# A change to a kernel

A Trainium2 kernel in raw Bass. Each change is traced through the code before it is run; then its result is given, and at the end why.

## The inputs

From the reference program:

~~~python
D_MODEL = 2048
BATCH = 1
SEQ = 256
DEPTH = 1
N_MEM = 256
NORM_EPS = 1e-6
SSD_WIDTH = D_MODEL // 2
SSD_HEAD_DIM = 64
SSD_HEADS = SSD_WIDTH // SSD_HEAD_DIM
SSD_GROUPS = 2
SSD_HEADS_PER_GROUP = SSD_HEADS // SSD_GROUPS
SSD_STATE = 128
SSD_CONV = 4
SSD_CHUNK = 128
SSD_CONV_DIM = SSD_WIDTH + 2 * SSD_GROUPS * SSD_STATE
SSD_IN = SSD_WIDTH + SSD_CONV_DIM + SSD_HEADS
RWKV_WIDTH = D_MODEL - SSD_WIDTH
RWKV_HEAD_DIM = 64
RWKV_HEADS = RWKV_WIDTH // RWKV_HEAD_DIM
RWKV_DECAY_RANK = 96
RWKV_AAA_RANK = 96
RWKV_GATE_RANK = 256
RWKV_IN = 3 * RWKV_WIDTH + RWKV_DECAY_RANK + RWKV_AAA_RANK + RWKV_GATE_RANK
RWKV_LN_EPS = 64e-5
MIX_WIDTH = SSD_WIDTH + RWKV_WIDTH
D_IN = SSD_IN + RWKV_IN
XATTN_HEADS = 4
XATTN_HEAD_DIM = D_MODEL // XATTN_HEADS
D_FF = 4 * D_MODEL
GRID_W = 64
CTX_LEN = 256
D_MIX = D_MODEL
HEAD_DIM = 128
NA_WIDTH = D_MIX // 2
NA_HEADS = NA_WIDTH // HEAD_DIM
NA_KH = 8
NA_KW = 16
FN_WIDTH = D_MIX // 4
FN_GROUPS = 4
HY_ORDER = 2
HY_BANDS = 16
def setup_inputs(seed=0):
    out = dict(first_inputs(seed))
    for name, value in second_inputs(seed + 1).items():
        if name != "x":
            out[name + "_2"] = value
    return out
def setup_inputs(seed=0):
    import zlib
    import numpy as np
    out = dict(_drawn_inputs(seed))
    spreads = {}
    factors = {'norm_mix_g': 2.709,
     'ssd_conv_b': 6.753,
     'ssd_norm_g': 4.999,
     'rwkv_w2': 7.308,
     'rwkv_a0': 4.184,
     'rwkv_k_k': 4.581,
     'rwkv_k_a': 3.123,
     'rwkv_ln_w': 8.0,
     'rwkv_ln_b': 8.0,
     'norm_x_g': 8.0,
     'norm_mem_g': 8.0,
     'norm_ffn_g': 3.398,
     'final_norm_g': 2.852,
     'norm1_g_2': 8.0,
     'norm2_g_2': 21.844,
     'na_rpb_2': 64.0,
     'hy_conv_b_2': 40.078,
     'hy_b1_2': 7.274,
     'hy_b2_2': 8.0,
     'hy_freq_2': 8.0,
     'hy_bias_2': 8.0,
     'mix_norm_g_2': 35.392,
     'ffn_conv_b_2': 24.304,
     'final_norm_g_2': 20.679}
    for name, (base, spread) in spreads.items():
        noise = np.random.default_rng([zlib.crc32(name.encode()), seed]).standard_normal(out[name].shape)
        drawn = base * np.exp(spread * noise) if base else spread * noise
        out[name] = jnp.asarray(drawn.astype(out[name].dtype))
    for name, factor in factors.items():
        out[name] = (out[name] * factor).astype(out[name].dtype)
    return out
~~~

## The kernel

This version passes the check below. Parts that the changes do not touch are left out, as marked.

~~~python
from contextlib import ExitStack
import concourse.bass as bass
from concourse import mybir
F32 = mybir.dt.float32
F32R = mybir.dt.float32r
ACT = mybir.ActivationFunctionType
ALU = mybir.AluOpType
AX_X = mybir.AxisListType.X
ADD, SUB, MUL, MAX, MIN = ALU.add, ALU.subtract, ALU.mult, ALU.max, ALU.min
P = 128
T = 256
NR = 6
NH = 4
CS = 1024
# ... lines 15 to 31 left out
    out, at = {}, 0
# ... lines 33 to 38 left out
        self.sem, self.by, self.n, self.points, self.total = sem, by, 0, {}, 0
    def up(self, *points):
        self.n += self.by
        for point in points:
            self.points[point] = self.n
        return self.sem, self.by
    def at(self, *point):
        return self.sem, self.points.get(point[0] if len(point) == 1 else point, self.by)
    def now(self):
        return self.sem, self.n
# ... lines 49 to 69 left out
class Side:
# ... lines 71 to 83 left out
    def beside(self, product, every=1.0):
        for _ in product:
            self.due = min(self.due, 0.0) + every
            while self.due > 0 and self.parts:
                self.due -= self.step()
# ... lines 89 to 91 left out
    def rest(self):
        while self.parts:
            self.step()
# ... lines 95 to 97 left out
        for part in list(live):
# ... lines 99 to 103 left out
    for _ in range(n):
# ... lines 105 to 107 left out
def build(nc, A_, out):
    top = ExitStack()
    with top:
        counts = []
        def count(name, by=1):
            counts.append(Count(top.enter_context(nc.semaphore("s_" + name)), by))
# ... lines 114 to 116 left out
        def scope(side="left"):
            st = ExitStack()
            return st, lambda name, shape, dt=F32: st.enter_context(nc.sbuf_tensor(name, shape, dt, side=side))
        base, new = scope()
        PSUM = top.enter_context(nc.psum_tensor("psum", [P, 8, 512], F32))
        WRAW = [new(f"wraw{i}", [P, CS]) for i in range(NR)]
        WHI = [new(f"whi{i}", [P, CS], F32R) for i in range(NH)]
        WLO = [new(f"wlo{i}", [P, CS], F32R) for i in range(NH)]
# ... lines 125 to 127 left out
        MOD = new("mod", [P, 96, 2])
        GS = new("gs", [P, 3, 16])
        SF = new("sf", [P, 31, 2])
# ... lines 131 to 138 stand in the diff
        rm128 = M1[:, len(MATS1) * P:len(MATS1) * P + T]
        rm64 = M1[:, len(MATS1) * P + T:len(MATS1) * P + 2 * T]
        YS = new("ys", [P, 8, T])
        MO0 = new("mo_0", [P, CN])
        sx, new = scope()
# ... lines 144 to 146 left out
        sp, new = scope()
# ... lines 148 to 158 left out
        rk, new = scope("right")
        RK = new("rk", [P, 28, T + 1])
        sb, new = scope()
# ... lines 162 to 164 left out
        sc, new = scope()
# ... lines 166 to 181 left out
        sx, new = scope()
# ... lines 183 to 186 left out
        sx, new = scope()
# ... lines 188 to 201 left out
        mask = {n: M1C[:, i, 0:64] for i, n in enumerate(["eye"] + MATS1[1:])}
        sx.close()
        sm.close()
        rk.close()
# ... lines 206 to 213 stand in the diff
        AC2 = new("acc4b", [P, T])
        SQ2 = new("sq4", [P, 2, T])
        RS = new("rs4", [P, 2, T])
        SMX = new("sm4", [P, 8, 4])
        s5, new = scope()
        KX = new("kx", [P, 16, T])
        VX = new("vx", [P, 2, 2048])
        QT = new("qt", [P, 16, T])
        PT = TM[:, 4:8, :].rearrange("p (a m) t -> p a m t", a=2)
        s5.close()
        r1, new = scope("right")
        CH = new("chi", [P, 16, T], F32R)
        CL = new("clo", [P, 16, T], F32R)
        s5, new = scope()
        CX = new("cx", [P, 16, T])
        RB = new("rb", [P, 4, T])
# ... lines 230 to 233 left out
        s6, new = scope()
# ... lines 235 to 238 left out
        s6c, new = scope()
# ... lines 240 to 242 left out
        s7, new = scope()
# ... lines 244 to 250 left out
        s8, new = scope()
# ... lines 252 to 258 left out
        s9, new = scope()
# ... lines 260 to 267 left out
        s4, new = scope()
        TMA = new("tma", [P, 8, T])
# ... lines 270 to 277 stand in the diff
        CV = new("cv", [P, 2, T])
        UB = new("ub", [P, 4, T])
# ... lines 280 to 287 left out
        hi, lo, mm = count("hi"), count("lo"), count("mm")
        ev_a, ev_v = count("evac_act"), count("evac_dve")
        ada = Stage(count, "ada")
        fn, spt, ssd, mem, rw, mx = (Stage(count, n) for n in ("fnorm", "spec", "ssd", "mem", "rwkv", "mix"))
        res, xat, ctx, ff1, sn = (Stage(count, n) for n in ("res", "xattn", "ctx", "ffn1", "norm2"))
        inn, nat, hyn, fou, mgd, ff2 = (Stage(count, n) for n in ("inner", "na", "hyena", "fourier", "merged", "ffn2"))
        d_pk, d_mt, d_x0, d_m1, d_sel = (landing(n) for n in ("pk", "mt", "x0", "m1", "sel"))
        d_h1, d_h3, d_df0, d_spec, d_mem, d_w2, d_g2 = (landing(n) for n in ("h1", "h3", "df0", "spec", "mem", "w2", "g2"))
        d_stg = [landing("stg0"), landing("stg1")]
        d_xt, d_kx, d_cx, d_ms, d_df, d_fc, d_sp, d_out = (landing(n) for n in ("xt", "kx", "cx", "ms", "df", "fc", "sp", "out"))
# ... lines 298 to 315 stand in the diff
            PL[name] = plan("ada_w_2", 0, 16, cols(512 * a, 512 * b), (ada, 0))
            for n, (g, _, _, _) in enumerate(PL[name]):
                blocks_made[g] = ("ada", a + n)
                ADA[g] = a + n
        PL = {}
        plan_ada("ada0", 0, NA0)
        PL["in_ssd"] = plan("w_in", 0, 16, cols(0, 2560) + [(2560, 128)], ("a", 0))
        PL["in_rwkv"] = plan("w_in", 0, 16, cols(2576, 5648, 256) + [(5648, 224), (5840, 256)], ("a", 0))
        plan_ada("ada1", NA0, NA1)
# ... lines 325 to 348 stand in the diff
            return t[:, 0:m * n].rearrange("p (m n) -> p m n", n=n)
        def landed(e, i):
# ... lines 351 to 353 left out
        def product_done(e, name):
            e.wait_ge(*mm.at("chunk", final(name)))
        def tile_of(g, q):
            return PSUM[:, 2 * (g % 2) + q // 2, (q % 2) * T:(q % 2) * T + T]
        def banks_free(e, g):
            if g < 2:
                return
            by, n = blocks_made[g - 2]
            if by == "ada":
                e.wait_ge(*ada.a.at("mo", n))
                e.wait_ge(*ada.v.at("mod", n))
            elif by == "a":
                e.wait_ge(*ev_a.at("blk", g - 2))
            else:
                e.wait_ge(*ev_v.at("blk", g - 2))
        def split_hi(e, i):
            if i < len(chunks) and i not in plain:
                landed(e, i)
                if i >= NH:
                    e.wait_ge(*mm.at("chunk", i - NH))
                e.activation(view(WHI[i % NH], i), view(WRAW[i % NR], i), ACT.Copy).then_inc(*hi.up(i))
        def split_lo(e, i):
            if i < len(chunks) and i not in plain:
                e.wait_ge(*hi.at(i))
                if i >= NH:
                    e.wait_ge(*mm.at("chunk", i - NH))
                e.tensor_tensor(view(WLO[i % NH], i), view(WRAW[i % NR], i), view(WHI[i % NH], i).bitcast(F32),
                                SUB).then_inc(*lo.up(i))
# ... lines 382 to 403 stand in the diff
                for ci, (i, k0, m) in enumerate(ids):
                    e.wait_ge(*lo.at(i))
                    if bi == 0:
                        need(e, k0 + m - 1)
                    if k0 == 0:
                        banks_free(e, g)
                    nt = len(at) * len(pairs)
                    w_hi, w_lo = view(WHI[i % NH], i), view(WLO[i % NH], i)
                    for j, s in enumerate(at):
                        for r, (XH, XL) in enumerate(pairs):
                            q = j * len(pairs) + r
                            o = tile_of(g, q)
                            for kk in range(m):
                                k = k0 + kk
                                last = i == ids[-1][0] and kk == m - 1
                                e.matmul(o, w_hi[:, kk, s:s + 128], XH[:, k, :], start=k == 0 and q % 2 == 0, stop=False,
                                         skip_group_check=True)
                                e.matmul(o, w_hi[:, kk, s:s + 128], XL[:, k, :], start=False, stop=False, skip_group_check=True)
                                x = e.matmul(o, w_lo[:, kk, s:s + 128], XH[:, k, :], start=False, stop=last, skip_group_check=True)
                                ends = [("tile", g, t) for t in range(q - q % 2, q + 1)] if last and (q % 2 or q == nt - 1) else []
                                if kk == m - 1 and j == len(at) - 1 and r == len(pairs) - 1:
                                    ends.append(("chunk", i))
                                if ends:
                                    x.then_inc(*mm.up(*ends))
# ... lines 428 to 433 stand in the diff
                    e.wait_ge(*lo.at(i))
                    if bi == 0:
                        need(e, k0 + m - 1)
                    if k0 == 0:
                        banks_free(e, g)
                    w_hi, w_lo = view(WHI[i % NH], i), view(WLO[i % NH], i)
                    for r, (XH, XL, sl) in enumerate(lhs):
                        o = tok_tile(g, r, n)
                        for kk in range(m):
                            k = k0 + kk
                            last = i == ids[-1][0] and kk == m - 1
                            e.matmul(o, XH[:, k, sl], w_hi[:, kk, 0:n], start=k == 0 and r * n % 512 == 0, stop=False,
                                     skip_group_check=True)
                            e.matmul(o, XL[:, k, sl], w_hi[:, kk, 0:n], start=False, stop=False, skip_group_check=True)
                            x = e.matmul(o, XH[:, k, sl], w_lo[:, kk, 0:n], start=False, stop=last, skip_group_check=True)
                            per = 512 // n
                            ends = [("tile", g, t) for t in range(r - r % per, r + 1)] if last and r % per == per - 1 else []
# ... lines 451 to 457 left out
        def tok_stream(e, split, ahead, blocks, nr, evac=None):
# ... lines 459 to 475 left out
        def ada_p(e, name, mo):
# ... lines 477 to 483 left out
            for bi, (g, c0, n, ids) in enumerate(PL[name]):
                for ci, (i, k0, m) in enumerate(ids):
# ... lines 486 to 492 left out
                    if ci % 2:
# ... lines 494 to 497 left out
                        ends = [("chunk", i - 1), ("chunk", i)]
# ... lines 499 to 530 left out
        def norm_a(e, s, src, tmp, rs, n_eps, H, gain=None, shift=None, need=None):
# ... lines 532 to 576 left out
        def norm_p(e, s, tmp, need=None):
# ... lines 578 to 594 left out
        def norm_v(e, s, src, tmp, rs, H, L, gain, shift, free=None, gains=None):
# ... lines 596 to 1024 left out
        def half_g(e, hf):
            c0, p0 = 512 * hf, 4 * hf
# ... lines 1027 to 1129 left out
            e.tensor_tensor(KK[:, :, :], KK[:, :, :], RN, MUL).then_inc(*rw.v.up(("kk", hf)))
# ... lines 1131 to 1137 left out
            e.tensor_tensor(CC[:, :, :], CC[:, :, :], kq, MUL).then_inc(*rw.v.up(("kt", hf)))
# ... lines 1139 to 1497 left out
        def xv_evac_a(e, g, r, bi, n, what):
# ... lines 1499 to 1503 left out
            e.dma_start(VXD[:, r, 512 * bi:512 * bi + 512], s).then_inc(*d_stg[r].up("all"))
        def mixed_of(g):
            return YS[:, 4 * g:4 * g + 4, :] if g < 2 else UU(4 * g - 8, 4 * g - 4)
        def mix_a(e, g):
# ... lines 1508 to 1511 left out
            e.activation(HH[:, 4 * g:4 * g + 4, :], mixed_of(g), ACT.Copy).then_inc(*mx.a.up(("hi", g)))
        def mix_v(e, g):
            e.wait_ge(*mx.a.at("hi", g))
# ... lines 1515 to 1525 stand in the diff
                e.wait_ge(*res.g.at(key, name, t - 2))
            e.activation(acc if t == 0 else sq[:, t % 2, :], XT[:, t, :], ACT.Square,
                         scale=1.0 if gain is None else gain(t)).then_inc(*res.a.up((key, name, t)))
        def squares_g(e, name, t, acc, sq, key):
            if t:
                e.wait_ge(*res.a.at(key, name, t))
                if t > 1:
                    e.wait_ge(*res.g.at(key, name, t - 1))
                e.tensor_tensor(acc, acc, sq[:, t % 2, :], ADD).then_inc(*res.g.up((key, name, t)))
        def operand_a(e, name, t, gain):
            e.activation(GH[:, t, :], XT[:, t, :], ACT.Copy, scale=col(gain, t)).then_inc(*res.a.up(("hi", name, t)))
        def operand_v(e, name, t, gain):
            e.wait_ge(*res.a.at("hi", name, t))
            e.scalar_tensor_tensor(GL[:, t, :], XT[:, t, :], col(gain, t), GH[:, t, :].bitcast(F32), MUL,
                                   SUB).then_inc(*res.v.up(("lo", name, t)))
        def next_a(e, name, t, gain):
            squares_a(e, name, t, ACC[:, :], SQ2, "acc")
            operand_a(e, name, t, gain)
        def factor_p(e, name, acc, bank=4, key="acc"):
            e.wait_ge(*res.g.at(key, name, 15))
            e.matmul(PSUM[:, bank, 0:T], ones, acc, start=True, stop=True).then_inc(*res.p.up(("ss", key, name)))
# ... lines 1547 to 1602 left out
        def xhead_a(e, hd):
            if hd == 0:
                product_done(e, "out")
            for st in range(2):
# ... lines 1607 to 1611 left out
                e.activation(TM[:, u % 4, :], PSUM[:, 4, 0:T], ACT.Exp, bias=s[:, 1:2], scale=XSC,
                             accum_out=s[:, 2:3]).then_inc(*xat.a.up(("e", u)))
                yield
                e.wait_ge(*xat.p.at("pt", u))
                if hd > 1:
                    e.wait_ge(*xat.p.at("pv", 4 * (hd - 2) + 3))
                e.activation(PT[:, hd % 2, :, 128 * st:128 * st + 128], PSUM[:, 5, 0:256].rearrange("p (m s) -> p m s", m=2),
                             ACT.Copy).then_inc(*xat.a.up(("ptc", u)))
                yield
            for d in range(4):
                dt = 4 * hd + d
                e.wait_ge(*xat.p.at("pv", dt))
# ... lines 1624 to 1639 stand in the diff
                product_done(e, f"dn{i - 1}" if i else "xo")
            e.wait_ge(*ev_v.at("up", i, t))
            e.activation(r, r, ACT.Square).then_inc(*ff1.a.up())
            e.wait_ge(*ff1.a.now())
            e.activation(HH[:, t, :], r, ACT.Copy).then_inc(*ff1.a.up(("hi", i, t)))
        def up_post_v(e, i, t):
            e.wait_ge(*ff1.a.at("hi", i, t))
            e.tensor_tensor(HL[:, t, :], RB[:, t % 4, :], HH[:, t, :].bitcast(F32), SUB).then_inc(*ff1.v.up(("lo", i, t)))
# ... lines 1648 to 1895 left out
                e.tensor_tensor(GL[:, k:k + 4, :], Y2[:, k:k + 4, :], GH[:, k:k + 4, :].bitcast(F32), SUB).then_inc(*mgd.v.up(("lo", k)))
# ... lines 1897 to 2004 left out
        def second_v(e):
            factor_v(e, "out2", RSA[:, 0, :])
            e.wait_ge(*res.v.now())
# ... lines 2008 to 2010 left out
        def gate_evac_a(e, i, g, q, t, what):
            gt = 11 * i + t
            e.wait_ge(*mm.at("tile", g, q))
            before = conv_before(gt)
            if before is None:
# ... lines 2016 to 2022 stand in the diff
                return gt - 4
            return None if i == 0 else 11 * (i - 1) + (t + 8 if t < 3 else 7)
        def gate_post_v(e, i, t):
# ... lines 2026 to 2032 stand in the diff
            e.tensor_scalar(b, src[:, 2:T + 2], col("ff_cw", 88 + gt), None, MUL).then_inc(*ff2.v.up())
            e.wait_ge(*ff2.v.now())
            e.scalar_tensor_tensor(b, src[:, 1:T + 1], col("ff_cw", 44 + gt), b, MUL, ADD).then_inc(*ff2.v.up())
            e.wait_ge(*ff2.v.now())
            e.scalar_tensor_tensor(b, src[:, 0:T], col("ff_cw", gt), b, MUL, ADD).then_inc(*ff2.v.up(("conv", gt)))
        def gate_post_a(e, i, t):
            gt = 11 * i + t
            e.wait_ge(*ff2.v.at("conv", gt))
            if i:
                e.wait_ge(*ev_v.at("u", gt - 11))
# ... lines 2043 to 2051 stand in the diff
                product_done(e, f"dd{i - 1}")
            e.wait_ge(*ev_v.at("u", gt))
            e.activation(FH[:, t, :], UB[:, t % 4, :], ACT.Copy).then_inc(*ff2.a.up(("hi", gt)))
        def uu_post_v(e, i, t):
            gt = 11 * i + t
            e.wait_ge(*ff2.a.at("hi", gt))
            e.tensor_tensor(FL[:, t, :], UB[:, t % 4, :], FH[:, t, :].bitcast(F32), SUB).then_inc(*ff2.v.up(("lo", gt)))
        def sync(e):
            e.dma_start(PK[:, :], A_["pack"]).then_inc(*d_pk.up("all"))
            e.dma_start(MT[:, :], A_["mats"]).then_inc(*d_mt.up("all"))
# ... lines 2062 to 2072 left out
        def tensor(e):
# ... lines 2074 to 2089 left out
            side.beside(gemm_p(e, PL["xk"], [(HH, HL)], lambda e, k: e.wait_ge(*mem.v.at("lo", 3))), 1.25)
            side.beside(gemm_tok_p(e, PL["xv"], [(HH, HL, slice(0, 128)), (HH, HL, slice(128, 256))], lambda e, k: None), 1.25)
            side.upto("half0")
# ... lines 2093 to 2115 stand in the diff
            side.rest()
            e.wait_ge(*inn.v.at("lo", 3))
            e.wait_ge(*ctx.v.at("lo", 3))
            for _ in gemm_p(e, PL["k2"], [(GH, GL), (CH, CL)], lambda e, k: None):
# ... lines 2120 to 2129 left out
            def rest():
                yield from merged_p(e, 0, 8, 1024)
                yield from fourier_p(e)
                yield from merged_p(e, 8, 12, 512)
            nat.ended(e)
            side = Side(alternate(rest(), hyena_p(e)), merged_p(e, 12, 16, 512))
# ... lines 2136 to 2153 stand in the diff
            ada_first_v(e)
            split_lo(e, 0)
            split_lo(e, 1)
            side = Side(idle(5), norm_v(e, fn, X0, TM1, RS1[:, :], HH, HL, lambda j: col("norm_mix_g", j), None), spectrum_v(e))
# ... lines 2158 to 2182 left out
            e.wait_ge(*d_xt.at("all"))
            for _ in stream(e, split_lo, 2, PL["out"], lambda e, g, q, t, what: add_v(e, "out", g, q, t, what),
# ... lines 2185 to 2212 stand in the diff
            for i in range(4):
# ... lines 2214 to 2220 stand in the diff
            side.rest()
            for _ in stream(e, split_lo, 2, PL["k2"]):
# ... lines 2223 to 2231 left out
            def rest():
                yield from merged_v(e, 0, 8, 1024)
                yield from idle(8)
                yield from merged_v(e, 8, 12, 512)
# ... lines 2236 to 2242 left out
            for _ in stream(e, split_lo, 2, PL["out2"],
                            lambda e, g, q, t, what: add_v(e, "out2", g, q, t, what, lambda t: MOD[:, 32 + t, 0:1])):
                pass
            side = Side(second_v(e))
# ... lines 2247 to 2260 stand in the diff
            for j in range(16):
                x = e.scalar_tensor_tensor(XT[:, j, :], XT[:, j, :], col("final_g2", j), RSA[:, 0, :], MUL, MUL)
                if j % 4 == 3:
                    x.then_inc(*sn.v.up(("final", j)))
        def scalar(e):
# ... lines 2266 to 2268 left out
            side = Side(idle(5), norm_a(e, fn, X0, TM1, RS1[:, :], "eps6", HH, None, None, lambda e: e.wait_ge(*d_x0.at("all"))),
# ... lines 2270 to 2293 left out
            side.rest()
            mix_a(e, 3)
            rw.ended(e)
# ... lines 2297 to 2329 stand in the diff
            side.beside(ada_a(e, "ada3", MO1))
            side.rest()
# ... lines 2332 to 2343 left out
            def rest():
                yield from merged_a(e, 0, 8, 1024)
                yield from fourier_a(e)
                yield from merged_a(e, 8, 12, 512)
# ... lines 2348 to 2351 left out
            side.rest()
            mgd.ended(e)
            hyn.ended(e)
# ... lines 2355 to 2361 stand in the diff
            side.beside(ada_a(e, "ada5", MO3[:, :]))
            side.rest()
            for i in range(4):
# ... lines 2365 to 2378 stand in the diff
            ada_first_g(e)
            e.dma_start(X0[:, :, :], A_["x"]).then_inc(*d_x0.up("all"))
# ... lines 2381 to 2463 left out
def _layout(inp):
# ... lines 2465 to 2467 left out
    def cols(v, n=None):
        v = np.asarray(v).reshape(-1)
        return np.ascontiguousarray(v.reshape(-1, 128).T)
# ... lines 2471 to 2529 left out
    lo, hi = np.log(1e-2) / 1.5, np.log(1e-2) / 0.3
# ... lines 2531 to 2562 left out
~~~

## The check

Each version is built for the chip and then run in the instruction-level simulator with its race detector on. The run must end, and the outputs must be finite and agree with the reference within bounds. A version can fail by a data race, a semaphore race, a deadlock, NaN or inf, wrong values, a read of memory that it has not written, or a refusal by the build. The simulator fills memory that was never written with NaN and refuses most reads of bytes that still belong to an earlier tile.

## Change 1, to the kernel above

~~~diff
--- before.py
+++ after.py
@@ -131,8 +131,8 @@
         CB = new("comb", [P, 2])
         ident, ones, bones = (MT[:, i * P:(i + 1) * P] for i in range(3))
         s1, new = scope()
-        HH = new("h1hi", [P, 16, T], F32R)
-        HL = new("h1lo", [P, 16, T], F32R)
+        HX = new("h1", [P, 16, 2 * T], F32R)
+        HH, HL = HX[:, :, 0:T], HX[:, :, T:2 * T]
         sm, new = scope()
         M1 = new("m1", [P, len(MATS1) * P + 2 * T])
         m1 = {n: M1[:, i * P:(i + 1) * P] for i, n in enumerate(MATS1)}
@@ -206,8 +206,8 @@
         xt, new = scope("right")
         XT = new("xt", [P, 16, T])
         r0, new = scope("right")
-        GH = new("ghi", [P, 16, T], F32R)
-        GL = new("glo", [P, 16, T], F32R)
+        GX = new("g", [P, 16, 2 * T], F32R)
+        GH, GL = GX[:, :, 0:T], GX[:, :, T:2 * T]
         s4, new = scope()
         TM = new("tm4", [P, 8, T])
         ACC = new("acc4", [P, T])
@@ -270,8 +270,8 @@
         ACA = new("acca", [P, T])
         SQA = new("sqa", [P, 2, T])
         RSA = new("rsa", [P, 2, T])
-        FH = new("h2hi", [P, 11, T], F32R)
-        FL = new("h2lo", [P, 11, T], F32R)
+        FX = new("h2", [P, 11, 2 * T], F32R)
+        FH, FL = FX[:, :, 0:T], FX[:, :, T:2 * T]
         GA = new("ga", [P, 11, T])
         MO3 = new("mo_3", [P, CN])
         GP = new("gp", [P, 4, T + 2])
@@ -298,18 +298,23 @@
         d_bi = [landing("bi0"), landing("bi1")]
         fills = count("fills")
         chunks, blocks_made, ADA = [], [], {}
-        def plan(w, k0, kt, spans, by):
+        def plan(w, k0, kt, spans, by, together=1):
             made = []
-            for c0, n in spans:
-                ids = []
-                ck = min(CS // n, 4)
+            for group in [spans[:together]] + [[span] for span in spans[together:]]:
+                ck = min(CS // group[0][1], 4)
+                ids = [[] for _ in group]
                 for k in range(0, kt, ck):
                     m = min(ck, kt - k)
-                    ids.append((len(chunks), k, m))
-                    chunks.append((A_[w][(k0 + k) * P:(k0 + k + m) * P, c0:c0 + n].rearrange("(k p) n -> p k n", p=P), m, n))
-                made.append((len(blocks_made), c0, n, ids))
-                blocks_made.append(by)
+                    for (c0, n), mine in zip(group, ids):
+                        mine.append((len(chunks), k, m))
+                        chunks.append((A_[w][(k0 + k) * P:(k0 + k + m) * P, c0:c0 + n].rearrange("(k p) n -> p k n", p=P), m, n))
+                for (c0, n), mine in zip(group, ids):
+                    made.append((len(blocks_made), c0, n, mine))
+                    blocks_made.append(by)
             return made
+        def in_order(blocks):
+            return sorted((i, bi, ci, g, n, k0, m, ids) for bi, (g, c0, n, ids) in enumerate(blocks)
+                          for ci, (i, k0, m) in enumerate(ids))
         def cols(a, b, step=CN):
             return [(c, min(step, b - c)) for c in range(a, b, step)]
         def plan_ada(name, a, b):
@@ -325,24 +330,24 @@
         PL["xk"] = plan("xattn_wk", 0, 16, cols(0, 2048, 256), ("a", 0))
         PL["xv"] = plan("xattn_wv", 0, 16, cols(0, 2048), ("a", 0))
         plan_ada("ada2", NA1, NA2)
-        PL["out"] = plan("w_out", 0, 16, cols(0, 2048), ("v", 0))
-        PL["xq"] = plan("xattn_wq", 0, 16, cols(0, 2048), ("v", 0))
-        PL["xo"] = plan("xattn_wo", 0, 16, cols(0, 2048), ("v", 0))
+        PL["out"] = plan("w_out", 0, 16, cols(0, 2048, 256), ("v", 0))
+        PL["xq"] = plan("xattn_wq", 0, 16, cols(0, 2048, 256), ("v", 0))
+        PL["xo"] = plan("xattn_wo", 0, 16, cols(0, 2048, 256), ("v", 0), 2)
         for i in range(4):
-            PL[f"up{i}"] = plan("ffn_w1", 0, 16, cols(2048 * i, 2048 * i + 2048), ("v", 0))
-            PL[f"dn{i}"] = plan("ffn_w2", 16 * i, 16, cols(0, 2048), ("v", 0))
+            PL[f"up{i}"] = plan("ffn_w1", 0, 16, cols(2048 * i, 2048 * i + 2048, 256), ("v", 0))
+            PL[f"dn{i}"] = plan("ffn_w2", 16 * i, 16, cols(0, 2048, 256), ("v", 0))
         plan_ada("ada3", NA2, NA3)
         PL["k2"] = plan("w_in_2", 0, 16, cols(1024, 2048, 256), ("a", 0))
         PL["v2"] = plan("w_in_2", 0, 16, cols(2048, 3072, 256), ("a", 0))
         PL["q2"] = plan("w_in_2", 0, 16, cols(0, 1024), ("a", 0))
         PL["fh"] = plan("w_in_2", 0, 16, cols(3072, 5120), ("a", 0))
         plan_ada("ada4", NA3, NA4)
-        PL["out2"] = plan("w_out_2", 0, 16, cols(0, 2048), ("v", 0))
+        PL["out2"] = plan("w_out_2", 0, 16, cols(0, 2048, 256), ("v", 0))
         plan_ada("ada5", NA4, 24)
         for i in range(4):
-            PL[f"ga{i}"] = plan("ffn_w_up_2", 0, 16, cols(1408 * i, 1408 * i + 1408), ("a", 0))
-            PL[f"uu{i}"] = plan("ffn_w_up_2", 0, 16, cols(5632 + 1408 * i, 5632 + 1408 * i + 1408), ("v", 0))
-            PL[f"dd{i}"] = plan("ffn_w_down_2", 11 * i, 11, cols(0, 2048), ("v", 0))
+            PL[f"ga{i}"] = plan("ffn_w_up_2", 0, 16, cols(1408 * i, 1408 * i + 1408, 256), ("v", 0))
+            PL[f"uu{i}"] = plan("ffn_w_up_2", 0, 16, cols(5632 + 1408 * i, 5632 + 1408 * i + 1408, 256), ("v", 0))
+            PL[f"dd{i}"] = plan("ffn_w_down_2", 11 * i, 11, cols(0, 2048, 256), ("v", 0))
         plain = {i for n in range(6) for _, _, _, ids in PL[f"ada{n}"] for i, _, _ in ids}
         def view(t, i):
             _, m, n = chunks[i]
@@ -382,22 +387,22 @@
         def no_split(e, i):
             pass
         def stream(e, split, ahead, blocks, evac=None, post=None, carry=None, per=1):
-            before = 0
+            done = []
             t = 0
-            for bi, (g, c0, n, ids) in enumerate(blocks):
-                for ci, (i, k0, m) in enumerate(ids):
-                    split(e, i + ahead)
-                    if bi == 0 and carry:
-                        carry(e, ci)
-                    if bi and post and ci < before:
-                        post(e, t - before + ci)
-                    yield
-                nt = per * (2 if n == 224 else n // 128)
-                for q in range(nt):
-                    if evac:
-                        evac(e, g, q, t, "blk" if q == nt - 1 else "part")
-                    t += 1
-                before = nt
+            for i, bi, ci, g, n, k0, m, ids in in_order(blocks):
+                split(e, i + ahead)
+                if bi == 0 and carry:
+                    carry(e, ci)
+                if post and done:
+                    post(e, done.pop(0))
+                yield
+                if i == ids[-1][0]:
+                    nt = per * (2 if n == 224 else n // 128)
+                    for q in range(nt):
+                        if evac:
+                            evac(e, g, q, t, "blk" if q == nt - 1 else "part")
+                        done.append(t)
+                        t += 1
         def gemm_p(e, blocks, pairs, need, starts=None, carry=None):
             for bi, (g, c0, n, ids) in enumerate(blocks):
                 at = starts(n) if starts else [128 * j for j in range(n // 128)]
@@ -428,6 +433,35 @@
                     if bi == 0 and carry:
                         carry(e, ci)
                     yield
+        def gemm_wide_p(e, blocks, X, need, carry=None):
+            for i, bi, ci, g, n, k0, m, ids in in_order(blocks):
+                e.wait_ge(*lo.at(i))
+                if bi == 0:
+                    need(e, k0 + m - 1)
+                if k0 == 0:
+                    banks_free(e, g)
+                w_hi, w_lo = view(WHI[i % NH], i), view(WLO[i % NH], i)
+                for j in range(n // 128):
+                    s = 128 * j
+                    for kk in range(m):
+                        k = k0 + kk
+                        last = i == ids[-1][0] and kk == m - 1
+                        e.matmul(both_of(g, j), w_hi[:, kk, s:s + 128], X[:, k, :], start=k == 0, stop=False, skip_group_check=True)
+                        x = e.matmul(first_of(g, j), w_lo[:, kk, s:s + 128], X[:, k, 0:T], start=False, stop=last, skip_group_check=True)
+                    ends = [("tile", g, j)] if last else []
+                    if j == n // 128 - 1:
+                        ends.append(("chunk", i))
+                    if ends:
+                        x.then_inc(*mm.up(*ends))
+                if bi == 0 and carry:
+                    carry(e, ci)
+                yield
+        def both_of(g, q):
+            return PSUM[:, 2 * (g % 2) + q, :]
+        def first_of(g, q):
+            return PSUM[:, 2 * (g % 2) + q, 0:T]
+        def second_of(g, q):
+            return PSUM[:, 2 * (g % 2) + q, T:2 * T]
         def gemm_tok_p(e, blocks, lhs, need):
             for bi, (g, c0, n, ids) in enumerate(blocks):
                 for i, k0, m in ids:
@@ -1515,11 +1549,14 @@
             e.tensor_tensor(HL[:, 4 * g:4 * g + 4, :], mixed_of(g), HH[:, 4 * g:4 * g + 4, :].bitcast(F32), SUB).then_inc(*mx.v.up(("lo", g)))
         def add_v(e, name, g, q, t, what, scale=None):
             e.wait_ge(*mm.at("tile", g, q))
-            if scale is None:
-                x = e.tensor_tensor(XT[:, t, :], tile_of(g, q), XT[:, t, :], ADD)
-            else:
-                x = e.scalar_tensor_tensor(XT[:, t, :], tile_of(g, q), scale(t), XT[:, t, :], MUL, ADD)
-            x.then_inc(*ev_v.up((what, g), ("x", name, t)))
+            for n, half in enumerate((second_of(g, q), first_of(g, q))):
+                if n:
+                    e.wait_ge(*ev_v.now())
+                if scale is None:
+                    x = e.tensor_tensor(XT[:, t, :], half, XT[:, t, :], ADD)
+                else:
+                    x = e.scalar_tensor_tensor(XT[:, t, :], half, scale(t), XT[:, t, :], MUL, ADD)
+                x.then_inc(*(ev_v.up((what, g), ("x", name, t)) if n else ev_v.up()))
         def squares_a(e, name, t, acc, sq, key, gain=None):
             e.wait_ge(*ev_v.at("x", name, t))
             if t > 2:
@@ -1624,16 +1661,32 @@
                 e.activation(HH[:, dt, :], PSUM[:, 6 + d % 2, 0:T], ACT.Copy).then_inc(*xat.a.up(("oh", dt)))
                 yield
         def q_evac_v(e, g, q, t, what):
-            e.wait_ge(*mm.at("tile", g, q))
+            e.wait_ge(*ev_a.at("q", t))
+            e.tensor_tensor(QT[:, t, :], first_of(g, q), QT[:, t, :], ADD).then_inc(*ev_v.up((what, g)))
             if t == 0:
                 e.wait_ge(*res.v.at("rs", "out"))
-            e.tensor_tensor(QT[:, t, :], tile_of(g, q), RS[:, 0, :], MUL).then_inc(*ev_v.up((what, g), ("q", t)))
+            e.wait_ge(*ev_v.now())
+            e.tensor_tensor(QT[:, t, :], QT[:, t, :], RS[:, 0, :], MUL).then_inc(*ev_v.up(("q", t)))
+        def q_evac_a(e, g, q, t, what):
+            e.wait_ge(*mm.at("tile", g, q))
+            e.activation(QT[:, t, :], second_of(g, q), ACT.Copy).then_inc(*ev_a.up(("q", t)))
         def up_evac_v(e, i, g, q, t, what):
+            r = RB[:, t % 4, :]
+            e.wait_ge(*ev_a.at("up", i, t))
+            e.tensor_tensor(r, first_of(g, q), r, ADD).then_inc(*ev_v.up((what, g)))
+            if i == 0 and t == 0:
+                e.wait_ge(*res.v.at("rs", "xo"))
+            e.wait_ge(*ev_v.now())
+            e.scalar_tensor_tensor(r, r, 0.0, RS[:, 0, :], MAX, MUL).then_inc(*ev_v.up(("up", i, t)))
+        def up_evac_a(e, i, g, q, t, what):
             e.wait_ge(*mm.at("tile", g, q))
             if i == 0 and t == 0:
-                e.wait_ge(*res.v.at("rs", "xo"))
                 xat.ended(e)
-            e.scalar_tensor_tensor(RB[:, t % 4, :], tile_of(g, q), 0.0, RS[:, 0, :], MAX, MUL).then_inc(*ev_v.up((what, g), ("up", i, t)))
+            if t > 3:
+                e.wait_ge(*ff1.v.at("lo", i, t - 4))
+            elif i:
+                e.wait_ge(*ff1.v.at("lo", i - 1, 12 + t))
+            e.activation(RB[:, t % 4, :], second_of(g, q), ACT.Copy).then_inc(*ev_a.up(("up", i, t)))
         def up_post_a(e, i, t):
             r = RB[:, t % 4, :]
             if t == 0:
@@ -2016,7 +2069,12 @@
                 e.wait_ge(*fills.at("gpad"))
             else:
                 e.wait_ge(*ff2.v.at("conv", before))
-            e.activation(GP[:, t % 4, 1:T + 1], tile_of(g, q), ACT.Copy).then_inc(*ev_a.up((what, g), ("gate", gt)))
+            e.activation(GP[:, t % 4, 1:T + 1], second_of(g, q), ACT.Copy).then_inc(*ev_a.up(("gate", gt)))
+        def gate_evac_v(e, i, g, q, t, what):
+            gt = 11 * i + t
+            u = GP[:, t % 4, 1:T + 1]
+            e.wait_ge(*ev_a.at("gate", gt))
+            e.tensor_tensor(u, first_of(g, q), u, ADD).then_inc(*ev_v.up((what, g), ("gate", gt)))
         def conv_before(gt):
             i, t = gt // 11, gt % 11
             if t >= 4:
@@ -2026,7 +2084,7 @@
             gt = 11 * i + t
             b = CV[:, t % 2, :]
             src = GP[:, t % 4, :]
-            e.wait_ge(*ev_a.at("gate", gt))
+            e.wait_ge(*ev_v.at("gate", gt))
             before = gt - 2 if t > 1 else 11 * (i - 1) + (10 if t == 0 else 9) if i else None
             if before is not None:
                 e.wait_ge(*ff2.a.at("gelu", before))
@@ -2043,9 +2101,19 @@
             e.activation(GA[:, t, :], CV[:, t % 2, :], ACT.Gelu_apprx_tanh, bias=col("ff_cb", gt)).then_inc(*ff2.a.up(("gelu", gt)))
         def uu_evac_v(e, i, g, q, t, what):
             gt = 11 * i + t
+            u = UB[:, t % 4, :]
+            e.wait_ge(*ev_a.at("u", gt))
+            e.tensor_tensor(u, first_of(g, q), u, ADD).then_inc(*ev_v.up((what, g)))
+            e.wait_ge(*ev_v.now())
+            e.wait_ge(*ff2.a.at("gelu", gt))
+            e.tensor_tensor(u, u, GA[:, t, :], MUL).then_inc(*ev_v.up(("u", gt)))
+        def uu_evac_a(e, i, g, q, t, what):
+            gt = 11 * i + t
             e.wait_ge(*mm.at("tile", g, q))
-            e.wait_ge(*ff2.a.at("gelu", gt))
-            e.tensor_tensor(UB[:, t % 4, :], tile_of(g, q), GA[:, t, :], MUL).then_inc(*ev_v.up((what, g), ("u", gt)))
+            before = conv_before(gt)
+            if before is not None:
+                e.wait_ge(*ff2.v.at("lo", before))
+            e.activation(UB[:, t % 4, :], second_of(g, q), ACT.Copy).then_inc(*ev_a.up(("u", gt)))
         def uu_post_a(e, i, t):
             gt = 11 * i + t
             if t == 0 and i:
@@ -2093,23 +2161,23 @@
             side.beside(ada_p(e, "ada2", MO0[:, :]), 1.5)
             side.rest()
             e.wait_ge(*rw.a.end())
-            for _ in gemm_p(e, PL["out"], [(HH, HL)], lambda e, k: e.wait_ge(*mx.v.at("lo", k // 4))):
+            for _ in gemm_wide_p(e, PL["out"], HX, lambda e, k: e.wait_ge(*mx.v.at("lo", k // 4))):
                 pass
             side = Side()
             e.wait_ge(*rw.v.end())
             for b in range(4):
-                side.beside(gemm_p(e, PL["xq"][b:b + 1], [(GH, GL)], lambda e, k: None if b else e.wait_ge(*res.v.at("lo", "out", k)),
-                                   None, (lambda e, ci: ci == 5 and factor_p(e, "out", ACC[:, :])) if b == 0 else None), 1.4)
+                side.beside(gemm_wide_p(e, PL["xq"][2 * b:2 * b + 2], GX, lambda e, k: None if b else e.wait_ge(*res.v.at("lo", "out", k)),
+                                        (lambda e, ci: ci == 3 and factor_p(e, "out", ACC[:, :])) if b == 0 else None), 1.4)
                 side.parts.append(xhead_p(e, b))
-            side.beside(gemm_p(e, PL["xo"][0:1], [(HH, HL)], lambda e, k: e.wait_ge(*xat.v.at("o", 4 * (k // 4) + 3))), 2.0)
-            side.rest()
-            for _ in gemm_p(e, PL["xo"][1:], [(HH, HL)], lambda e, k: None):
+            side.beside(gemm_wide_p(e, PL["xo"][0:2], HX, lambda e, k: e.wait_ge(*xat.v.at("o", 4 * (k // 4) + 3))), 2.0)
+            side.rest()
+            for _ in gemm_wide_p(e, PL["xo"][2:], HX, lambda e, k: None):
                 pass
             side = Side(idle(6), norm_p(e, ctx, TM, lambda e: e.wait_ge(*res.a.at("rt", "xo"))))
             for i in range(4):
-                side.beside(gemm_p(e, PL[f"up{i}"], [(GH, GL)], lambda e, k: None if i else e.wait_ge(*res.v.at("lo", "xo", k)),
-                                   None, (lambda e, ci: ci == 5 and factor_p(e, "xo", ACC[:, :])) if i == 0 else None))
-                side.beside(gemm_p(e, PL[f"dn{i}"], [(HH, HL)], lambda e, k: e.wait_ge(*ff1.v.at("lo", i, k))))
+                side.beside(gemm_wide_p(e, PL[f"up{i}"], GX, lambda e, k: None if i else e.wait_ge(*res.v.at("lo", "xo", k)),
+                                        (lambda e, ci: ci == 3 and factor_p(e, "xo", ACC[:, :])) if i == 0 else None))
+                side.beside(gemm_wide_p(e, PL[f"dn{i}"], HX, lambda e, k: e.wait_ge(*ff1.v.at("lo", i, k))))
             side.rest()
             side = Side(inner_p(e))
             side.beside(ada_p(e, "ada3", MO1))
@@ -2136,18 +2204,18 @@
             side.beside(ada_p(e, "ada4", MO2[:, :]))
             side.rest()
             e.wait_ge(*mgd.a.at("rt", 12))
-            for _ in gemm_p(e, PL["out2"], [(GH, GL)], lambda e, k: e.wait_ge(*mgd.v.at("lo", 4 * (k // 4)))):
+            for _ in gemm_wide_p(e, PL["out2"], GX, lambda e, k: e.wait_ge(*mgd.v.at("lo", 4 * (k // 4)))):
                 pass
             side = Side(second_p(e))
             side.beside(ada_p(e, "ada5", MO3[:, :]))
             side.rest()
             e.wait_ge(*sn.v.at("lo", 3))
             for i in range(4):
-                for _ in gemm_p(e, PL[f"ga{i}"], [(GH, GL)], lambda e, k: None):
+                for _ in gemm_wide_p(e, PL[f"ga{i}"], GX, lambda e, k: None):
                     pass
-                for _ in gemm_p(e, PL[f"uu{i}"], [(GH, GL)], lambda e, k: None):
+                for _ in gemm_wide_p(e, PL[f"uu{i}"], GX, lambda e, k: None):
                     pass
-                for _ in gemm_p(e, PL[f"dd{i}"], [(FH, FL)], lambda e, k: e.wait_ge(*ff2.v.at("lo", 11 * i + k))):
+                for _ in gemm_wide_p(e, PL[f"dd{i}"], FX, lambda e, k: e.wait_ge(*ff2.v.at("lo", 11 * i + k))):
                     pass
             factor_p(e, "dd3", ACA[:, :])
         def vector(e):
@@ -2185,28 +2253,28 @@
                             lambda e, t: operand_v(e, "out", t, "norm_x_g")):
                 pass
             def out_carry(e, ci):
-                if ci < 4:
-                    operand_v(e, "out", 12 + ci, "norm_x_g")
-                if ci == 5:
+                if ci < 2:
+                    operand_v(e, "out", 14 + ci, "norm_x_g")
+                if ci == 3:
                     factor_v(e, "out", RS[:, 0, :])
             side = Side()
             for b in range(4):
-                side.beside(stream(e, split_lo, 2, PL["xq"][b:b + 1], lambda e, g, q, t, what: q_evac_v(e, g, q, 4 * b + t, what),
+                side.beside(stream(e, split_lo, 2, PL["xq"][2 * b:2 * b + 2], lambda e, g, q, t, what: q_evac_v(e, g, q, 4 * b + t, what),
                                    None, out_carry if b == 0 else None), 1.4)
                 side.parts.append(xhead_v(e, b))
-            side.beside(stream(e, split_lo, 2, PL["xo"][0:1], lambda e, g, q, t, what: add_v(e, "xo", g, q, t, what)), 2.0)
+            side.beside(stream(e, split_lo, 2, PL["xo"][0:2], lambda e, g, q, t, what: add_v(e, "xo", g, q, t, what)), 2.0)
             side.rest()
             product_done(e, "xq")
             def xo_first(e, ci):
                 if ci < 4:
                     operand_v(e, "xo", ci, "norm_ffn_g")
-            for _ in stream(e, split_lo, 2, PL["xo"][1:], lambda e, g, q, t, what: add_v(e, "xo", g, q, 4 + t, what),
+            for _ in stream(e, split_lo, 2, PL["xo"][2:], lambda e, g, q, t, what: add_v(e, "xo", g, q, 4 + t, what),
                             lambda e, t: operand_v(e, "xo", 4 + t, "norm_ffn_g"), xo_first):
                 pass
             def xo_carry(e, ci):
-                if ci < 4:
-                    operand_v(e, "xo", 12 + ci, "norm_ffn_g")
-                if ci == 5:
+                if ci < 2:
+                    operand_v(e, "xo", 14 + ci, "norm_ffn_g")
+                if ci == 3:
                     factor_v(e, "xo", RS[:, 0, :])
             side = Side(idle(6), norm_v(e, ctx, CX, TM, RS[:, 1, :], CH, CL, lambda j: GS[:, 0, j:j + 1],
                                         lambda j: MOD[:, j, 1:2], None, ctx_gains_v))
@@ -2214,7 +2282,7 @@
                 side.beside(stream(e, split_lo, 2, PL[f"up{i}"], lambda e, g, q, t, what: up_evac_v(e, i, g, q, t, what),
                                    lambda e, t: up_post_v(e, i, t), xo_carry if i == 0 else None))
                 side.beside(stream(e, split_lo, 2, PL[f"dn{i}"], lambda e, g, q, t, what: add_v(e, f"dn{i}", g, q, t, what), None,
-                                   lambda e, ci: ci < 4 and up_post_v(e, i, 12 + ci)))
+                                   lambda e, ci: ci < 2 and up_post_v(e, i, 14 + ci)))
             side.rest()
             side = Side(inner_v(e))
             side.beside(ada_v(e, "ada3"))
@@ -2247,14 +2315,15 @@
             side.beside(ada_v(e, "ada5"))
             side.rest()
             for i in range(4):
-                for _ in stream(e, split_lo, 2, PL[f"ga{i}"], None, lambda e, t: gate_post_v(e, i, t)):
+                for _ in stream(e, split_lo, 2, PL[f"ga{i}"], lambda e, g, q, t, what: gate_evac_v(e, i, g, q, t, what),
+                                lambda e, t: gate_post_v(e, i, t)):
                     pass
                 for _ in stream(e, split_lo, 2, PL[f"uu{i}"], lambda e, g, q, t, what: uu_evac_v(e, i, g, q, t, what),
-                                lambda e, t: uu_post_v(e, i, t), lambda e, ci: ci < 3 and gate_post_v(e, i, 8 + ci)):
+                                lambda e, t: uu_post_v(e, i, t), lambda e, ci: ci < 1 and gate_post_v(e, i, 10)):
                     pass
                 for _ in stream(e, split_lo, 2, PL[f"dd{i}"],
                                 lambda e, g, q, t, what: add_v(e, f"dd{i}", g, q, t, what, lambda t: MOD[:, 80 + t, 0:1]), None,
-                                lambda e, ci: ci < 3 and uu_post_v(e, i, 8 + ci)):
+                                lambda e, ci: ci < 1 and uu_post_v(e, i, 10)):
                     pass
             factor_v(e, "dd3", RSA[:, 0, :])
             e.wait_ge(*res.v.now())
@@ -2297,33 +2366,34 @@
             for _ in stream(e, split_hi, 3, PL["out"], None, lambda e, t: next_a(e, "out", t, "norm_x_g")):
                 pass
             def out_carry(e, ci):
-                if ci < 4:
-                    next_a(e, "out", 12 + ci, "norm_x_g")
-                if ci == 5:
+                if ci < 2:
+                    next_a(e, "out", 14 + ci, "norm_x_g")
+                if ci == 3:
                     factor_a(e, "out", RS[:, 0, :])
             side = Side()
             for b in range(4):
-                side.beside(stream(e, split_hi, 3, PL["xq"][b:b + 1], None, None, out_carry if b == 0 else None), 1.4)
+                side.beside(stream(e, split_hi, 3, PL["xq"][2 * b:2 * b + 2], lambda e, g, q, t, what: q_evac_a(e, g, q, 4 * b + t, what),
+                                   None, out_carry if b == 0 else None), 1.4)
                 side.parts.append(xhead_a(e, b))
-            side.beside(stream(e, split_hi, 3, PL["xo"][0:1]), 2.0)
+            side.beside(stream(e, split_hi, 3, PL["xo"][0:2]), 2.0)
             side.rest()
             product_done(e, "xq")
-            for _ in stream(e, split_hi, 3, PL["xo"][1:], None, lambda e, t: next_a(e, "xo", 4 + t, "norm_ffn_g"),
+            for _ in stream(e, split_hi, 3, PL["xo"][2:], None, lambda e, t: next_a(e, "xo", 4 + t, "norm_ffn_g"),
                             lambda e, ci: ci < 4 and next_a(e, "xo", ci, "norm_ffn_g")):
                 pass
             def xo_carry(e, ci):
-                if ci < 4:
-                    next_a(e, "xo", 12 + ci, "norm_ffn_g")
-                if ci == 5:
+                if ci < 2:
+                    next_a(e, "xo", 14 + ci, "norm_ffn_g")
+                if ci == 3:
                     factor_a(e, "xo", RS[:, 0, :])
             side = Side(idle(6), norm_a(e, ctx, CX, TM, RS[:, 1, :], "eps6", CH, lambda j: GS[:, 0, j:j + 1],
                                         lambda j: MOD[:, j, 1:2], lambda e: e.wait_ge(*d_cx.at("all"))))
             for i in range(4):
-                side.beside(stream(e, split_hi, 3, PL[f"up{i}"], None, lambda e, t: up_post_a(e, i, t), xo_carry if i == 0 else None))
+                side.beside(stream(e, split_hi, 3, PL[f"up{i}"], lambda e, g, q, t, what: up_evac_a(e, i, g, q, t, what), lambda e, t: up_post_a(e, i, t), xo_carry if i == 0 else None))
                 side.beside(stream(e, split_hi, 3, PL[f"dn{i}"], None, (lambda e, t: both_squares_a(e, t)) if i == 3 else None,
-                                   lambda e, ci: ci < 4 and up_post_a(e, i, 12 + ci)))
-            side.rest()
-            for t in range(12, 16):
+                                   lambda e, ci: ci < 2 and up_post_a(e, i, 14 + ci)))
+            side.rest()
+            for t in range(14, 16):
                 both_squares_a(e, t)
             ff1.ended(e)
             side = Side(inner_a(e))
@@ -2355,7 +2425,7 @@
             fou.ended(e)
             for _ in stream(e, split_hi, 3, PL["out2"], None, lambda e, t: squares_a(e, "out2", t, ACA[:, :], SQA, "acc")):
                 pass
-            for t in range(12, 16):
+            for t in range(14, 16):
                 squares_a(e, "out2", t, ACA[:, :], SQA, "acc")
             side = Side(second_a(e))
             e.wait_ge(*sn.v.at("gain"))
@@ -2365,14 +2435,14 @@
                 for _ in stream(e, split_hi, 3, PL[f"ga{i}"], lambda e, g, q, t, what: gate_evac_a(e, i, g, q, t, what),
                                 lambda e, t: gate_post_a(e, i, t)):
                     pass
-                for _ in stream(e, split_hi, 3, PL[f"uu{i}"], None, lambda e, t: uu_post_a(e, i, t),
-                                lambda e, ci: ci < 3 and gate_post_a(e, i, 8 + ci)):
+                for _ in stream(e, split_hi, 3, PL[f"uu{i}"], lambda e, g, q, t, what: uu_evac_a(e, i, g, q, t, what), lambda e, t: uu_post_a(e, i, t),
+                                lambda e, ci: ci < 1 and gate_post_a(e, i, 10)):
                     pass
                 for _ in stream(e, split_hi, 3, PL[f"dd{i}"], None,
                                 (lambda e, t: squares_a(e, "dd3", t, ACA[:, :], SQA, "acc")) if i == 3 else None,
-                                lambda e, ci: ci < 3 and uu_post_a(e, i, 8 + ci)):
+                                lambda e, ci: ci < 1 and uu_post_a(e, i, 10)):
                     pass
-            for t in range(12, 16):
+            for t in range(14, 16):
                 squares_a(e, "dd3", t, ACA[:, :], SQA, "acc")
             factor_a(e, "dd3", RSA[:, 0, :])
         def gpsimd(e):
~~~

### Trace

1. Hunks in order.
 - `HH/HL`, `GH/GL` and `FH/FL` become slices of `HX`, `GX`, `FX`, with 2*T columns per k and the same bytes.
 - `plan` gains `together`; `in_order` sorts chunks by number.
 - The out, xq, xo, up, dn, out2, ga, uu and dd products move to 256-column blocks; xo interleaves its first two.
 - `stream` keeps a `done` list.
 - `gemm_wide_p`, `both_of`, `first_of`, `second_of` are added, one bank per tile.
 - `add_v` becomes two adds. The q, up, gate and uu evacuations become an ACT copy of the second half, then DVE work.
 - Callers, carries and tails change from 12 to 14, from 8 to 10, and from ci 5 to ci 3.

2. Arithmetic. The first matmul puts w_hi·[XH|XL] in 512 fp32 columns, 2048 bytes, exactly one bank. The second adds w_lo·XH to columns 0..255. The halves sum to the old three products. `start=k == 0` falls on the wide matmul, so the bank's bits are cleared and all 512 columns set; the narrow one then accumulates. j=0 and j=1 have different banks (0,1 or 2,3), so neither start disturbs the other. A moving width of 512 is within the limit in the Trainium skill's TensorE page. The second half never gets `stop=True`; that flag has no observable hardware effect, and the matmuls carry `skip_group_check=True`.

3. Chunk counts. A 2048-column product had 4 blocks of 8 chunks and now has 8 of 4: 32 both ways. ga/uu had 512, 512, 384 with 8 chunks each, 24; now five of 256 and one of 128, 4 each, 24. dd had 4×6, now 8×3 (m = 4, 4, 3), 24. Each chunk fits CS=1024. Side pacing keeps its number of positions.

4. `together=2`. xo chunks alternate A,B at the same k. `need` runs only for bi 0, but A's chunk with that k precedes B's. A and B have opposite parity, so they hold separate banks. Sorting never compares lists, since i is unique.

5. Posts. Block b's two tiles are popped at the first two positions of block b+1. In a 16-tile product, 14 and 15 remain, and `14 + ci` for ci<2, or the tail loop `range(14, 16)`, takes them. In ga/uu, tiles 8 and 9 pop in the 128-column block, leaving 10, which the `ci < 1` carry takes. `xo_first` uses ci 0..3 for tiles 0..3, and the block has exactly four chunks. `PL["xo"][2:]` posts 4..13, leaving 14, 15.

6. Factor timing. On PE, chunk 3 of xq needs `lo` 15, made by DVE at position 1. `factor_p` follows at ci 3, as do `factor_a` and `factor_v`. The first q evacuation comes after position 3, so `res.v.at("rs", "out")` was issued earlier. With xo/up, the side's `idle(6)` still puts the context norm after the factor.

7. Do ACT and DVE read one bank together? ACT reads `second_of`; DVE waits `ev_a.at("q", t)`, `("up", i, t)`, `("gate", gt)` or `("u", gt)` before `first_of` of that tile. In `add_v` only DVE reads. The next tile is in another bank. Closed by those waits.

8. In-place chains on DVE. `add_v` waits `ev_v.now()` between adds; q, up and uu wait `ev_v.now()` before the multiply; `gate_post_v` waits `ev_v.at("gate", gt)`. Each has a single PSUM input. The Trainium skill's VectorE page requires such a wait for a same-engine read-after-write, and it is present.

9. Bank release. For v blocks, `(what, g)` is on DVE's last PSUM read, after ACT's read. For ga, the plan now says `("v", 0)`, and `gate_evac_a` no longer raises `(what, g)`; `gate_evac_v` raises it on ev_v. `banks_free` calls `ev_v.at("blk", g - 2)`, a point that `gate_evac_v` raises. Does PE overwrite unread banks?

10. Follow ga2 with relative chunks 8..11. PE first waits `lo.at(8)`. DVE issues `split_lo(8)` at position 6. ga0 ended at position 3, where both adds were issued; positions 4 and 5 ran `gate_post_v` for tiles 0 and 1, each waiting `ev_v.at("gate", gt)`, hence completed reads. Each add had waited for ACT's copy. So both reads precede lo(8), and lo(8) precedes PE. The `lo` chain gives the same order as the named wait.

11. Edges of that. uu0 at relative 24 reuses ga4's banks (16..19): posts at 20 and 21, lo(24) at position 22. uu1 at 28 reuses ga5's bank (20..23): tile 10 is posted by the carry at position 24, lo(28) at position 26. ga0 and ga1 look at ada or dd blocks, and dd at uu blocks, whose `blk` points exist. The order holds everywhere, through the named wait, and for ga's banks through lo too.

12. SBUF slots now written by ACT. RB: t>3 waits `lo(i, t-4)`; else the previous i's 12+t; same t%4. UB and GP: `conv_before` gives t-4, or 8, 9, 10, 7 for t 0..3, again the same slot. UB's `lo` follows `hi`, so both readers are done. GA reuse waits `ev_v.at("u", gt - 11)`, now the final multiply. QT tiles are written once; PE passed `rw.v.end()` and `rw.a.end()` before xq, and ACT passed `rw.ended`. For RB's region, `xat.ended(e)` moved to ACT; DVE inherits it through `ev_a.at("up", ...)`.

13. Deadlock. At block end, ACT's evacuation waits a PE tile whose chunk needs hi and lo issued two or three positions earlier. DVE's waits that ACT copy. Slot waits name tiles two blocks back, posted one block back. uu tile 10 needs gelu 10, done by ACT's carry at uu position 0. dd's last chunk needs lo 10, from the carry at dd position 0. The step alignment inside `xhead_v` and the left-out part of `xhead_a` is not shown; nor is gpsimd's squares loop.

14. Layout. Interleaved slices keep dim 0 as partitions and unit steps in T. `HH[:, 4 * g:4 * g + 4, :]` stays three-dimensional, and `X[:, k, :]` is contiguous. Total space is unchanged. Left-out users of HH or HL as whole tensors cannot be checked.

15. Weighing. No certain fault is found. The riskiest access is PE's write of ga banks; it is closed by `banks_free`, and also by `e.wait_ge(*lo.at(i))` together with `e.wait_ge(*ev_v.at("gate", gt))` ahead of that split. The forecast is a pass, with leftover risk of a bank race or of ordering in unseen lines.

Verdict before the run: it passes the check (chance of passing: 77 in 100).

### Result

The version passed the check. It also gave the right result on a Trainium2 chip.

## Why change 1 passed

A near version deadlocked:

~~~text
DeadlockException: Deadlock detected!
simulate(): machine quiescent with 46 timeline(s) still parked — deadlock:
  core 0 I-25221: parked on SemWait { wait: SyncWait { sync_type: semaphore, id: 145, ant_name: Some("s_xattn_act"), wait_mode: sem_ge_imm, wait_value: Some(31), wait_reg: None }, receive_overhead_ns: 7 }
  core 0 I-30991: parked on SemWait { wait: SyncWait { sync_type: semaphore, id: 143, ant_name: Some("s_xattn_pe"), wait_mode: sem_ge_imm, wait_value: Some(31), wait_reg: None }, receive_overhead_ns: 8 }
[cut]
~~~

From that version to this one:

~~~diff
--- before.py
+++ after.py
@@ -299,16 +299,21 @@
         fills = count("fills")
         chunks, blocks_made, ADA = [], [], {}
-        def plan(w, k0, kt, spans, by):
+        def plan(w, k0, kt, spans, by, together=1):
             made = []
-            for c0, n in spans:
-                ids = []
-                ck = min(CS // n, 4)
+            for group in [spans[:together]] + [[span] for span in spans[together:]]:
+                ck = min(CS // group[0][1], 4)
+                ids = [[] for _ in group]
                 for k in range(0, kt, ck):
                     m = min(ck, kt - k)
-                    ids.append((len(chunks), k, m))
-                    chunks.append((A_[w][(k0 + k) * P:(k0 + k + m) * P, c0:c0 + n].rearrange("(k p) n -> p k n", p=P), m, n))
-                made.append((len(blocks_made), c0, n, ids))
-                blocks_made.append(by)
+                    for (c0, n), mine in zip(group, ids):
+                        mine.append((len(chunks), k, m))
+                        chunks.append((A_[w][(k0 + k) * P:(k0 + k + m) * P, c0:c0 + n].rearrange("(k p) n -> p k n", p=P), m, n))
+                for (c0, n), mine in zip(group, ids):
+                    made.append((len(blocks_made), c0, n, mine))
+                    blocks_made.append(by)
             return made
+        def in_order(blocks):
+            return sorted((i, bi, ci, g, n, k0, m, ids) for bi, (g, c0, n, ids) in enumerate(blocks)
+                          for ci, (i, k0, m) in enumerate(ids))
         def cols(a, b, step=CN):
             return [(c, min(step, b - c)) for c in range(a, b, step)]
@@ -328,5 +333,5 @@
         PL["out"] = plan("w_out", 0, 16, cols(0, 2048, 256), ("v", 0))
         PL["xq"] = plan("xattn_wq", 0, 16, cols(0, 2048, 256), ("v", 0))
-        PL["xo"] = plan("xattn_wo", 0, 16, cols(0, 2048, 256), ("v", 0))
+        PL["xo"] = plan("xattn_wo", 0, 16, cols(0, 2048, 256), ("v", 0), 2)
         for i in range(4):
             PL[f"up{i}"] = plan("ffn_w1", 0, 16, cols(2048 * i, 2048 * i + 2048, 256), ("v", 0))
@@ -383,20 +388,20 @@
             pass
         def stream(e, split, ahead, blocks, evac=None, post=None, carry=None, per=1):
-            before = 0
+            done = []
             t = 0
-            for bi, (g, c0, n, ids) in enumerate(blocks):
-                for ci, (i, k0, m) in enumerate(ids):
-                    split(e, i + ahead)
-                    if bi == 0 and carry:
-                        carry(e, ci)
-                    if bi and post and ci < before:
-                        post(e, t - before + ci)
-                    yield
-                nt = per * (2 if n == 224 else n // 128)
-                for q in range(nt):
-                    if evac:
-                        evac(e, g, q, t, "blk" if q == nt - 1 else "part")
-                    t += 1
-                before = nt
+            for i, bi, ci, g, n, k0, m, ids in in_order(blocks):
+                split(e, i + ahead)
+                if bi == 0 and carry:
+                    carry(e, ci)
+                if post and done:
+                    post(e, done.pop(0))
+                yield
+                if i == ids[-1][0]:
+                    nt = per * (2 if n == 224 else n // 128)
+                    for q in range(nt):
+                        if evac:
+                            evac(e, g, q, t, "blk" if q == nt - 1 else "part")
+                        done.append(t)
+                        t += 1
         def gemm_p(e, blocks, pairs, need, starts=None, carry=None):
             for bi, (g, c0, n, ids) in enumerate(blocks):
@@ -430,27 +435,26 @@
                     yield
         def gemm_wide_p(e, blocks, X, need, carry=None):
-            for bi, (g, c0, n, ids) in enumerate(blocks):
-                for ci, (i, k0, m) in enumerate(ids):
-                    e.wait_ge(*lo.at(i))
-                    if bi == 0:
-                        need(e, k0 + m - 1)
-                    if k0 == 0:
-                        banks_free(e, g)
-                    w_hi, w_lo = view(WHI[i % NH], i), view(WLO[i % NH], i)
-                    for j in range(n // 128):
-                        s = 128 * j
-                        for kk in range(m):
-                            k = k0 + kk
-                            last = i == ids[-1][0] and kk == m - 1
-                            e.matmul(both_of(g, j), w_hi[:, kk, s:s + 128], X[:, k, :], start=k == 0, stop=False, skip_group_check=True)
-                            x = e.matmul(first_of(g, j), w_lo[:, kk, s:s + 128], X[:, k, 0:T], start=False, stop=last, skip_group_check=True)
-                        ends = [("tile", g, j)] if last else []
-                        if j == n // 128 - 1:
-                            ends.append(("chunk", i))
-                        if ends:
-                            x.then_inc(*mm.up(*ends))
-                    if bi == 0 and carry:
-                        carry(e, ci)
-                    yield
+            for i, bi, ci, g, n, k0, m, ids in in_order(blocks):
+                e.wait_ge(*lo.at(i))
+                if bi == 0:
+                    need(e, k0 + m - 1)
+                if k0 == 0:
+                    banks_free(e, g)
+                w_hi, w_lo = view(WHI[i % NH], i), view(WLO[i % NH], i)
+                for j in range(n // 128):
+                    s = 128 * j
+                    for kk in range(m):
+                        k = k0 + kk
+                        last = i == ids[-1][0] and kk == m - 1
+                        e.matmul(both_of(g, j), w_hi[:, kk, s:s + 128], X[:, k, :], start=k == 0, stop=False, skip_group_check=True)
+                        x = e.matmul(first_of(g, j), w_lo[:, kk, s:s + 128], X[:, k, 0:T], start=False, stop=last, skip_group_check=True)
+                    ends = [("tile", g, j)] if last else []
+                    if j == n // 128 - 1:
+                        ends.append(("chunk", i))
+                    if ends:
+                        x.then_inc(*mm.up(*ends))
+                if bi == 0 and carry:
+                    carry(e, ci)
+                yield
         def both_of(g, q):
             return PSUM[:, 2 * (g % 2) + q, :]
~~~

The tightest place is the first part of `xo`, where PE still owes attention-head steps while it already waits for their results: `e.wait_ge(*xat.v.at("o", 4 * (k // 4) + 3))`. `side.beside(..., 2.0)` adds about two head steps after each yield. In the passing kernel, block 0 had eight chunks of two k, so the wait for "o" 15 first came at position 6, after six yields and all 8 steps of the last head.

The near version cut block 0 to four chunks of four k. The same wait came at position 3, after three yields and about 6 steps. PE, an in-order queue, then stood before head matmuls that it had yet to issue and on which "o" 15 depends. The message fits: one instruction is parked on `s_xattn_act` at 31 and another on `s_xattn_pe` at 31, so the head's cross-engine chain has stopped. Which engine each id belongs to is not printed, so the exact pair is likely only.

Here `plan("xattn_wo", ..., ("v", 0), 2)` numbers the chunks of two blocks alternately, and `in_order` makes PE, ACT and DVE follow those numbers. Block 0's chunks fall at positions 0, 2, 4 and 6, so "o" 15 is again needed at position 6. The rule comes from the code's issue order, with the message as support.

The trace in hindsight. The forecast was right, but the deciding place was not closed. Step 4 treats `together=2` as a matter of `need` order and bank parity; both are true, yet its purpose, delaying the "o" waits, is missed. Step 3's "Side pacing keeps its number of positions" is true (8 and 8) but does not locate the wait within them. Step 13 left "step alignment inside `xhead_v`" open and rested on left-out lines; the result settles that doubt, and the gpsimd one, for this version. Steps 9 to 11 correctly close the reuse of ga's banks: `lo` 8 is issued at position 6, after the posts at 4 and 5. The clean check and chip run agree with the bank ordering argued there.

To carry over. When chunk sizes change in a product interleaved with side work on the same in-order queue, count how many side steps are issued before each wait on that side work's results, and compare it with the passing version; equal total positions are not enough.
